# A change to a kernel

A Trainium2 kernel in raw Bass. Each change is traced through the code before it is run; then its result is given, and at the end why.

## The inputs

From the reference program:

~~~python
D_MODEL = 1024
BATCH = 1
SEQ = 512
DEPTH = 2
CHUNK = 64
Q_BLOCK = 128
EPS = 1e-6
NEG_INF = -1e30
MLA_HEADS = 8
QK_NOPE = 64
QK_ROPE = 32
V_HEAD = 64
Q_LORA = 256
KV_LORA = 128
ROPE_THETA = 10000.0
MLA_WIDTH = MLA_HEADS * V_HEAD
POOL_WINDOWS = (2, 4, 8, 16)
POOL_GROUPS = 4
POOL_GROUP_DIM = 64
POOL_WIDTH = POOL_GROUPS * POOL_GROUP_DIM
POOL_MAX_WIN = 16
SGU_BLOCK = 128
SGU_GROUPS = 4
SGU_GROUP_DIM = 64
SGU_WIDTH = SGU_GROUPS * SGU_GROUP_DIM
CONV_K = 3
CONV_WIDTH = 256
N_BRANCH = 4
D_FF = ((8 * D_MODEL + 3 * 256 - 1) // (3 * 256)) * 256
IN_SIZES = (Q_LORA, KV_LORA, QK_ROPE, POOL_WIDTH, SGU_WIDTH, SGU_WIDTH,
            CONV_WIDTH, CONV_WIDTH, CONV_WIDTH, N_BRANCH * D_MODEL)
IN_WIDTH = sum(IN_SIZES)
N_A = DEPTH // 2
N_B = DEPTH - N_A
LEFT_CHUNKS = 8
BAND = (LEFT_CHUNKS + 1) * CHUNK
PAD = LEFT_CHUNKS * CHUNK
D_RNN = D_MODEL
LRU_BLOCKS = 8
LRU_BW = D_RNN // LRU_BLOCKS
CONV_W = 4
LRU_C = 8.0
N_HEADS = 16
HEAD_DIM = D_MODEL // N_HEADS
def setup_inputs(seed=0):
    out = dict(first_inputs(seed))
    for name, value in second_inputs(seed + 1).items():
        if name != "x":
            out[name + "_2"] = value
    return out
def setup_inputs(seed=0):
    import zlib
    import numpy as np
    out = dict(_drawn_inputs(seed))
    spreads = {}
    factors = {'g_cq': 6.738,
     'g_ckv': 4.102,
     'a_norm_2': 4.298,
     'a_conv_b_2': 3.94,
     'a_b_gate_2': 8.0,
     'kv_norm_2': 8.0,
     'k_norm_2': 8.0,
     'b_norm_2': 8.0,
     'b_q_norm_2': 8.0,
     'b_rel_bias_2': 8.0}
    for name, (base, spread) in spreads.items():
        noise = np.random.default_rng([zlib.crc32(name.encode()), seed]).standard_normal(out[name].shape)
        drawn = base * np.exp(spread * noise) if base else spread * noise
        out[name] = __import__('jax').numpy.asarray(drawn.astype(out[name].dtype))
    for name, factor in factors.items():
        out[name] = (out[name] * factor).astype(out[name].dtype)
    return out
~~~

## The kernel

This version passes the check below. Parts that the changes do not touch are left out, as marked.

~~~python
import concourse.bass as bass
from concourse import mybir
from contextlib import ExitStack
F32 = mybir.dt.float32
F32R = mybir.dt.float32r
ALU = mybir.AluOpType
ACT = mybir.ActivationFunctionType
AX = mybir.AxisListType
P = 128
S = 512
D = 1024
DT = D // P
SCORE_AT = ((1, 384), (2, 0), (1, 0), (0, 0))
PROBS = 10 * P
# ... lines 15 to 26 left out
U_IN, U_SLOTS, U_YA, U_OUT = 18, 6 * H1 - 1, DT // 2, DT
U_FFN = 2 * FT + DT * len(CHUNKS)
U_LAYER = U_IN + U_SLOTS + U_YA + U_OUT + U_FFN
QK0, UV1 = 14, 17
N_OUT1, N_PART = 2 + 4 + 9 * H1 - 2 + DT, 1 + 3 * H1 - 1 + U_YA
H2, HD2 = 16, 64
QUARTERS = 4
U_AIN, U_AGATE, U_AOUT = 16, 2, DT
U_MLP = QUARTERS * 2 * DT
U_K, U_V, U_Q, U_O = DT, 8, DT, DT
U_SECOND = U_AIN + U_AGATE + U_AOUT + U_MLP + U_K + U_V + U_Q + U_O + U_MLP
NU = L1 * U_LAYER + U_SECOND
B2 = L1 * U_LAYER
# ... lines 40 to 45 left out
VCOL, NV = {}, 0
# ... lines 47 to 60 left out
SPLIT, SRC, _at, _src = {}, {}, 0, 0
# ... lines 62 to 66 left out
    SPLIT[_n], SRC[_n] = _at, _src
# ... lines 68 to 70 left out
def build(nc, xT, w_all, vecs, cossin, win_fix, pool_w, sgu_wT, sgu_b, sgu_g, bias2, outT):
    base = (nc.sbuf_base + 31) // 32 * 32
    place = [base]
    def at(name, shape, dt, offset):
        return nc.alloc_sbuf_tensor_at(name, shape, dt, offset=offset)
# ... lines 76 to 80 left out
    KB = 1024
    X = at("X", [P, DT, S], F32, room(16 * KB))
    w_hi = at("w_hi", [P, WSLOTS, UNIT], F32R, room(WSLOTS * 4 * KB))
    ow = room(WSLOTS * 4 * KB)
    w_raw = at("w_raw", [P, WSLOTS, UNIT], F32, ow)
    w_lo = at("w_lo", [P, WSLOTS, UNIT], F32R, ow)
    oh = room(32 * KB)
    H_hi = at("H_hi", [P, DT, S], F32R, oh)
    H_lo = at("H_lo", [P, DT, S], F32R, oh + 16 * KB)
    probs2 = at("probs2", [P, 4, PROBS], F32, oh)
    probsT2 = at("probsT2", [P, 2, 3 * S], F32, oh + 4 * (3 * PROBS + 1280))
    o1 = room(32 * KB)
    A = at("A", [P, 16, S], F32, o1)
    Q1 = at("Q1", [P, DT, S], F32, o1)
    K1 = at("K1", [P, DT, S], F32, o1 + 16 * KB)
    Mp = at("Mp", [P, DT, S], F32, o1)
    G0 = at("G0", [P, DT, S], F32, o1 + 16 * KB)
    M_hi = at("M_hi", [P, DT, S], F32R, o1)
    M_lo = at("M_lo", [P, DT, S], F32R, o1 + 16 * KB)
    gelu_g = at("gelu_g", [P, DT, S], F32, o1)
    rec = at("rec", [P, DT, S], F32, o1 + 16 * KB)
# ... lines 102 to 107 stand in the diff
    C_hi = at("C_hi", [P, 3, S], F32R, o3)
    C_lo = at("C_lo", [P, 3, S], F32R, o3 + 6 * KB)
    Z = at("Z", [P, 2, 528], F32, o3 + 12 * KB)
    ZW = 4224
    SA = at("SA", [P, 2, 528], F32, o3 + 12 * KB + ZW)
    SB = at("SB", [P, 2, 528], F32, o3 + 12 * KB + 2 * ZW)
    Zc = at("Zc", [P, 2, 528], F32, o3 + 17 * KB)
    probs = at("probs", [P, 1280], F32, o3 + 12 * KB)
    probsT = at("probsT", [P, 1280], F32, o3 + 17 * KB)
    V1 = at("V1", [P, 4, S], F32, o3 + 22 * KB)
    Qh = at("Qh", [P, S], F32, room(2 * KB))
    Kh = at("Kh", [P, S], F32, room(2 * KB))
# ... lines 120 to 122 left out
    lru_u = at("lru_u", [P, 4, S], F32, o3 + 18 * KB)
    fa = at("fa", [P, 2, S], F32, o3 + 16 * KB)
    fb = at("fb", [P, 2, S], F32, o3 + 20 * KB)
    V2 = at("V2", [P, 4, D], F32, o3)
    rel_bias = at("rel_bias", [P, H2, 2 * P], F32, o3 + 16 * KB)
    RS2 = at("RS2", [P, S], F32, room(2 * KB))
    RS = at("RS", [P, S], F32, room(2 * KB))
    og = room(6 * KB)
    ACC = at("ACC", [P, S], F32, og)
    SQ = at("SQ", [P, 2, S], F32, og + 2 * KB)
    G = at("G", [P, 3, S], F32, og)
    XS = at("XS", [P, 2, S], F32, room(4 * KB))
    V = at("V", [P, NV], F32, room(NV * 4))
    CS = at("CS", [P, S], F32, room(2 * KB))
# ... lines 137 to 146 left out
    hn = at("hn", [P, 4, 8], F32, room(128))
# ... lines 148 to 150 left out
    with ctx:
        ps = ctx.enter_context(nc.psum_tensor("ps", [P, 8, S], F32))
# ... lines 153 to 155 left out
        w_hi_ready, w_lo_ready, w_used, unit_out = sem("w_hi_ready"), sem("w_lo_ready"), sem("w_used"), sem("unit_out")
        w_lo_half = sem("w_lo_half")
        consts_loaded, consts_made = sem("consts_loaded"), sem("consts_made")
        x_loaded = [sem(f"x_loaded{k}") for k in range(DT)]
# ... lines 160 to 184 left out
        hn_sq, hn_mm, hn_mean, hn_root, hn_inv, hn_row, hn_turned, hn_done = (
            sem("hn_sq"), sem("hn_mm"), sem("hn_mean"), sem("hn_root"), sem("hn_inv"), sem("hn_row"), sem("hn_turned"), sem("hn_done"))
# ... lines 187 to 189 left out
        def v(name, k=0, n=1):
            return V[:, VCOL[name] + k:VCOL[name] + k + n]
# ... lines 192 to 197 left out
            return (3, 0) if u % 2 == 0 else (2, 1)
        def widths(u):
            return [P * (j + 1) for j in tiles_of(u)]
# ... lines 201 to 207 stand in the diff
            y = t[:, m, :].rearrange("p (q c) -> p q c", c=P)
            return y[:, 0:4:3, :] if u % 2 == 0 else y[:, 1:3, :]
        def scaled2(u):
# ... lines 211 to 217 left out
        def first_units(l):
            u = l * U_LAYER
            return dict(win=u, slots=u + U_IN, ya=u + U_IN + U_SLOTS, out=u + U_IN + U_SLOTS + U_YA,
                        ffn=u + U_IN + U_SLOTS + U_YA + U_OUT)
# ... lines 222 to 236 left out
        UAO = B2 + DT + U_AGATE + DT
# ... lines 238 to 241 left out
        UK = UM0 + U_MLP
        UVV = UK + U_K
        UQ = UVV + U_V
# ... lines 245 to 248 left out
        def _(eng):
            eng.dma_start(V[:], vecs).then_inc(consts_loaded, 16)
            eng.dma_start(w_raw[:, 0, :], w_all[0]).then_inc(w_loaded[0], 16)
            for k in range(DT):
                eng.dma_start(X[:, k, :], xT[k * P:(k + 1) * P, :]).then_inc(x_loaded[k], 16)
# ... lines 254 to 261 left out
            for k in range(DT):
                eng.wait_ge(x_done, XDONE["mlp1"] + k + 1)
                eng.dma_start(outT[k * P:(k + 1) * P, :], X[:, k, :]).then_inc(stored, 16)
            eng.wait_ge(stored, 16 * DT)
        @block.gpsimd
        def _(eng):
# ... lines 268 to 296 left out
            for h in range(H2):
                eng.wait_ge(hi_ready, SPLIT["att2"] + h + 1)
# ... lines 299 to 305 left out
        def _(act):
            def split_weights(u, c):
# ... lines 308 to 310 left out
                nc.scalar.activation(w_hi[:, c % WSLOTS, :], w_raw[:, c % WSLOTS, :], ACT.Copy).then_inc(w_hi_ready, 1)
            def tick(u, c=None):
                split_weights(u + AHEAD, (u if c is None else c) + AHEAD)
            def norm_tile(name, src, ready, k, split, dst):
                n, b, pb, t, on_pe = NORMS[name]
                if ready is x_loaded:
                    act.wait_ge(x_loaded[k], 16)
                else:
                    act.wait_ge(ready[0], ready[1] + k + 1)
                if on_pe:
                    nc.scalar.activation(dst(k), src(k), ACT.Copy, scale=v(name, k)).then_inc(hi_ready, 1)
                    if k >= 2:
                        act.wait_ge(sq_summed, pb // 8 * 7 + k - 1)
                    nc.scalar.activation(SQ[:, k % 2, :], src(k), ACT.Square).then_inc(sqp_ready, 1)
# ... lines 325 to 327 left out
                nc.scalar.activation(SQ[:, (b + k) % 2, :], src(k), ACT.Square).then_inc(sq_ready, 1)
                if split:
                    nc.scalar.activation(dst(k), src(k), ACT.Copy, scale=v(name, k)).then_inc(hi_ready, 1)
            def norm(name, src, ready, d, split=None, dst=None, meanwhile=None, by_token=False, after=None):
                n, b, pb, t, on_pe = NORMS[name]
                for k in range(t):
                    norm_tile(name, src, ready, k, split, dst)
                    if after:
                        after(k)
                norm_root(name, d, meanwhile, by_token)
            def norm_root(name, d, meanwhile=None, by_token=False):
# ... lines 339 to 344 left out
                if by_token:
                    nc.scalar.activation(st[:, 1, 8:12], ps[:, 7, 0:4], ACT.Sqrt, bias=v("eps"), scale=1.0 / d).then_inc(std_ready, 1)
                    return
                nc.scalar.activation(SQ[:, 0 if on_pe else (b + t) % 2, :], ps[:, 7, :], ACT.Sqrt, bias=v("eps"), scale=1.0 / d).then_inc(std_ready, 1)
# ... lines 349 to 356 left out
            def split_src(name, t, dst, src):
                for k in range(t):
                    act.wait_ge(src_ready, SRC[name] + k + 1)
                    nc.scalar.activation(dst(k), src(k), ACT.Copy).then_inc(hi_ready, 1)
# ... lines 361 to 368 left out
            def attention(g0, heads):
                def out_hi(g):
                    h = g - g0
                    act.wait_ge(scaled_done, h + 1)
                    nc.scalar.activation(of_tiles(Y_hi, h // 2, h), scaled2(h), ACT.Copy).then_inc(hi_ready, 1)
                for g in range(g0, g0 + heads):
# ... lines 375 to 381 left out
                    nc.scalar.activation(probsT2[:, h % 2, S:2 * S], ps[:, 5, :], ACT.Copy)
                    nc.scalar.activation(probsT2[:, h % 2, 2 * S:3 * S], ps[:, 6, :], ACT.Copy).then_inc(pt_a, 1)
# ... lines 384 to 388 left out
            def conv_hi(l):
                for k in range(2):
                    act.wait_ge(src_ready, SRC[f"conv{l}"] + k + 1)
                    nc.scalar.activation(Y_hi[:, 8 + k, :], XS[:, k, :], ACT.Copy).then_inc(hi_ready, 1)
            def gate(l, h, b):
                dst = G[:, b - 1, :] if b else G0[:, h, :]
                act.wait_ge(g_lin, l * 4 * DT + 4 * h + (b or 4))
                nc.scalar.activation(dst, dst, ACT.Sigmoid).then_inc(sig_done, 1)
            def slot(l, h):
# ... lines 398 to 407 left out
                for j in range(4):
                    w = P * (j + 1)
                    i = nc.scalar.activation(probs[:, off:off + w], score(j, 0, w), ACT.Exp, bias=st[:, g % 2, j:j + 1],
# ... lines 411 to 419 stand in the diff
                gate(l, h, 3)
                act.wait_ge(t_done, g + 1)
                if g and h % 2 == 0:
                    act.wait_ge(pv_done, g)
                nc.scalar.activation(turned1(h)[:, 0:S], ps[:, 0, :], ACT.Copy)
                nc.scalar.activation(turned1(h)[:, S:S + 384], ps[:, 1, 0:384], ACT.Copy).then_inc(pt_a, 1)
# ... lines 426 to 428 left out
                if h % 2:
                    act.wait_ge(pv_done, g + 1)
                    nc.scalar.activation(Y_hi[:, h // 2, :], ps[:, 3, :], ACT.Copy).then_inc(hi_ready, 1)
                tick(U["g"][0])
            def merge_hi(l, m):
# ... lines 434 to 441 stand in the diff
                if l:
                    act.wait_ge(w_used, U["win"])
                    act.wait_ge(lo_ready, SPLIT[f"conv{l - 1}"] + 2)
                    layer_tables()
                    norm(f"pre_mix{l}", lambda k: X[:, k, :], (x_done, XDONE[f"post_ffn{l - 1}"]), D, True, H_dst,
                         after=lambda k: tick(U["win"] + 1) if k == 3 else None)
                else:
                    split_weights(0, 0)
                    for k in range(DT):
# ... lines 451 to 460 stand in the diff
                norm(f"ckv{l}", lambda k: A[:, 2 + k, :], (unit_out, w0 + 2), 128, meanwhile=lambda: (tick(w0 + 5), tick(w0 + 6)))
                split_src(f"ckv{l}", 1, lambda k: C_hi[:, 2, :], xs(0))
                for u in range(w0 + 7, w0 + 10):
                    tick(u)
                act.wait_ge(br_mm, 3 * l + 1)
                for n in range(4):
                    nc.scalar.activation(SQ[:, 0, 0:256], ps[:, 5 + n // 2, (n % 2) * 256:(n % 2) * 256 + 256], ACT.Square,
                                         accum_out=st[:, 0, 8 + n:9 + n]).then_inc(a_chain, 1)
                    act.wait_ge(a_chain, 5 * l + n + 1)
                nc.scalar.activation(st[:, 1, 8:12], st[:, 0, 8:12], ACT.Sqrt, bias=v("eps"), scale=1.0 / 256).then_inc(a_chain, 1)
                act.wait_ge(a_chain, 5 * l + 5)
                tick(w0 + 10)
                tick(w0 + 11)
                act.wait_ge(br_mm, 3 * l + 2)
                for t in range(2):
                    for q in range(2):
                        r = slice(64 * q, 64 * q + 64)
                        i = nc.scalar.activation(Y_hi[r, 4 + t, :], ps[r, POOL_BANK[2 * t + q], :], ACT.Copy,
                                                 scale=V[r, VCOL[f"pool_scale{l}"] + t:VCOL[f"pool_scale{l}"] + t + 1])
                    i.then_inc(hi_ready, 1)
                for u in range(w0 + 12, w0 + 14):
                    tick(u)
                for k in range(2):
                    act.wait_ge(src_ready, SRC[f"sgu{l}"] + k + 1)
                    nc.scalar.activation(Y_hi[:, 6 + k, :], XS[:, k, :], ACT.Copy).then_inc(hi_ready, 1)
                for u in range(w0 + 14, w0 + U_IN):
                    tick(u)
# ... lines 488 to 497 stand in the diff
                    nc.scalar.activation(hn[:, 0, 0:1], ones[:, 0:1], ACT.Sqrt)
                    norm_root(name, D, by_token=True)
# ... lines 500 to 508 stand in the diff
                def ffn(size, off, u0, i, ticked=0, last=False):
                    for j in range(size):
                        e = off + j + l * FT
                        for q in range(2):
                            if 2 * j + q >= ticked:
                                tick(u0 + 2 * j + q if i is None else i * 24 + (u0 + 2 * j + q), u0 + 2 * j + q)
# ... lines 515 to 517 left out
                        act.wait_ge(src_ready, e + (1 + SRC[f"ffn{l}"] - l * FT))
                        nc.scalar.activation(Y_hi[:, j, :], XS[:, j % 2, :], ACT.Copy).then_inc(hi_ready, 1)
                    for m in range(DT):
                        tick(u0 + 2 * size + m if i is None else i * 24 + (u0 + 2 * size + m), u0 + 2 * size + m)
                        if last and m:
                            post_square(f"post_ffn{l}", U["ffn"] + U_FFN - DT, m - 1)
                ffn(8, 0, U["ffn"], 0, 4)
                ffn(8, 0, U["ffn"], 1)
                if l == 0:
                    act.wait_ge(lru_vec, 1)
                    nc.scalar.activation(sp[:, 8:16], sp[:, 0:8], ACT.Exp).then_inc(lru_act, 1)
# ... lines 529 to 537 stand in the diff
                nc.scalar.activation(Y_hi[:, k, :], rec[:, k, :], ACT.Copy).then_inc(hi_ready, 1)
            def gates(q):
                if q % 2:
                    act.wait_ge(w_used, U_GATE[q // 2] + 1)
                else:
                    act.wait_ge(lru_mm, q // 2 + 1)
                for n in (2 * q, 2 * q + 1):
                    b = 4 + 2 * (n % 2)
                    nc.scalar.activation(lru_r[:, n, :], ps[:, b, :], ACT.Sigmoid, bias=v("a_bg", 2 * n))
                    i = nc.scalar.activation(lru_i[:, n, :], ps[:, b + 1, :], ACT.Sigmoid, bias=v("a_bg", 2 * n + 1))
                i.then_inc(lru_sig, 1)
            def tap(k):
                act.wait_ge(unit_out, U_REC[k] + 1)
                nc.scalar.activation(tapped(k), recp[:, k, 3:515], ACT.Identity, bias=v("a_conv_b", k), scale=v("a_conv", 24 + k)).then_inc(rec_tap, 1)
            def tanh(ns):
                act.wait_ge(lru_sig, max(ns) // 2 + 1)
                for n in ns:
                    nc.scalar.activation(lru_t[:, n, :], lru_r[:, n, :], ACT.Tanh, scale=sp[:, 32 + n:33 + n]).then_inc(lru_tanh, 1)
            def decay(ns):
                act.wait_ge(lru_tanh, max(ns) + 1)
                for n in ns:
                    nc.scalar.activation(lru_r[:, n, :], lru_r[:, n, :], ACT.Exp, scale=sp[:, 24 + n:25 + n]).then_inc(lru_exp, 1)
            def square(ns):
                for n in ns:
                    act.wait_ge(lru_exp, n + 1)
                    nc.scalar.activation(spare(n) if n >= 4 else lru_u[:, n, :], lru_r[:, n, :], ACT.Square).then_inc(lru_sq, 1)
# ... lines 564 to 567 left out
            def gelu(n):
                act.wait_ge(gelu_in, n + 1)
                nc.scalar.activation(gelu_g[:, n, :], gelu_g[:, n, :], ACT.Gelu_apprx_tanh).then_inc(gelu_done, 1)
            def lru_hi(k):
                act.wait_ge(src_ready, SRC["lru"] + k + 1)
                nc.scalar.activation(Y_hi[:, k, :], spare(k), ACT.Copy).then_inc(hi_ready, 1)
            tick(B2 + 2)
            for k in range(3):
                tap(k)
            tick(B2 + 3)
            tick(B2 + 4)
            rec_hi(0)
            rec_hi(1)
            tap(3)
            tick(B2 + 5)
            rec_hi(2)
# ... lines 584 to 593 stand in the diff
            rec_hi(6)
            tick(B2 + 8)
            tick(B2 + 9)
            act.wait_ge(lru_vec, 2)
            tanh((0, 1, 2, 3))
            tap(7)
            decay((0, 1, 2, 3))
            tick(B2 + 10)
            rec_hi(7)
            square((0, 1, 2, 3))
            gates(2)
            tick(B2 + 11)
            sqrt((0, 1, 2, 3))
            tick(B2 + 12)
            gates(3)
            tanh((4, 5, 6, 7))
            tick(B2 + 13)
            decay((4, 5, 6, 7))
            tick(B2 + 14)
            square((4, 5, 6, 7))
            tick(B2 + 15)
            sqrt((4, 5, 6, 7))
            tick(B2 + 16)
            for n in range(5):
                gelu(n)
            tick(B2 + 17)
# ... lines 620 to 632 stand in the diff
                x_tile("mlp0", "a_out")(k - 1)
            def mlp(n, U0):
                x_tile(f"mlp{n}", "b_out" if n else "a_out")(DT - 1)
                tick(U0)
                norm_root(f"mlp{n}", D)
                def quarter(i, first, last):
                    for j in range(8):
# ... lines 640 to 645 left out
                        nc.scalar.activation(Y_hi[:, j, :], XS[:, j % 2, :], ACT.Copy).then_inc(hi_ready, 1)
# ... lines 647 to 654 left out
                quarter(QUARTERS - 1, False, True)
            mlp(0, UM0)
            act.dma_start(rel_bias[:], bias2).then_inc(bias_loaded, 16)
# ... lines 658 to 669 stand in the diff
            def head_row(i):
                act.wait_ge(hn_inv, i + 1)
                if i:
                    act.wait_ge(hn_turned, i)
                nc.scalar.activation(XS[:, 0, :].rearrange("p (n d) -> p n d", d=HD2), hn[:, 2, :, None].to_broadcast([P, 8, HD2]), ACT.Copy).then_inc(hn_row, 1)
            act.wait_ge(sq_added, NORMS["mlp1"][1])
            for t in range(8):
                if t:
# ... lines 678 to 684 stand in the diff
            for u in range(UVV + 1, UVV + 8):
                tick(u)
                if u >= UVV + 5:
                    for k in range(2 * (u - UVV - 5), 2 * (u - UVV - 5) + 2):
                        act.wait_ge(w_used, u)
                        nc.scalar.activation(H_hi[:, k, :], X[:, k, :], ACT.Copy, scale=v("b_norm", k)).then_inc(hi_ready, 1)
            act.wait_ge(w_used, UVV + 8)
            for k in (6, 7):
                nc.scalar.activation(H_hi[:, k, :], X[:, k, :], ACT.Copy, scale=v("b_norm", k)).then_inc(hi_ready, 1)
            for t in range(8):
                tick(UQ + t)
# ... lines 696 to 702 stand in the diff
                exps(2 * H1 + h)
            attention(2 * H1, H2)
            for k in range(DT):
# ... lines 706 to 711 left out
        def _(pe):
# ... lines 713 to 717 left out
            def unit(u, c, out, xh, xl, tiles, free, ready=None, squares=None, step=1, made=lo_ready):
                pe.wait_ge(w_lo_ready, u + 1)
                if free is not None:
                    pe.wait_ge(unit_out, free)
                s = c % WSLOTS
                for k in range(tiles):
                    if squares:
                        squares(k)
                    if ready is not None:
                        pe.wait_ge(made, ready + (step * (k + 1)))
                    m = three(out, w_hi[:, s, k * P:(k + 1) * P], w_lo[:, s, k * P:(k + 1) * P], xh(k), xl(k), k == 0, k == tiles - 1)
# ... lines 729 to 735 stand in the diff
                def tile(k):
                    pe.wait_ge(lo_ready, ready + k + 1)
                for k in range(wide):
                    tile(k)
# ... lines 740 to 745 stand in the diff
                    if squares:
                        squares(k)
                for u in range(u0, u0 + n):
                    for k in range(wide, DT):
                        if u == u0:
                            tile(k)
                        m = product(u, k)
                        if u == u0 and squares:
                            squares(k)
                    m.then_inc(w_used, 1)
            Hh, Hl = (lambda k: H_hi[:, k, :]), (lambda k: H_lo[:, k, :])
            Yh, Yl = (lambda k: Y_hi[:, k, :]), (lambda k: Y_lo[:, k, :])
            Mh, Ml = (lambda k: M_hi[:, k, :]), (lambda k: M_lo[:, k, :])
            def gemm(u0, n, xh, xl, tiles=8):
                for u in range(u0, u0 + n):
                    unit(u, u, ps[:, u % 4, :], xh, xl, tiles, u - 3 if u >= 4 else None)
            def square_sum(name):
                n, b, pb, t, on_pe = NORMS[name]
                def one(k):
# ... lines 765 to 767 left out
                    MM(ps[:, 7, :], ones[:], SQ[:, k % 2, :], start=k == 0, stop=k == t - 1).then_inc(sq_summed if k < t - 1 else ssum_ready, 1)
                return one
            def norm(name):
                n, b, pb, t, on_pe = NORMS[name]
                if on_pe:
                    for k in range(t):
                        square_sum(name)(k)
                    return
                pe.wait_ge(sq_added, b + t)
                if n:
                    pe.wait_ge(std_ready, n)
                MM(ps[:, 7, :], ones[:], ACC[:], start=True, stop=True).then_inc(ssum_ready, 1)
# ... lines 780 to 805 left out
            def scores(u):
                m, w = u // 2, widths(u)
                if u % 2 == 0:
                    pe.wait_ge(hn_done, 8 + m + 1)
                if u:
                    pe.wait_ge(s_free, u)
# ... lines 812 to 819 stand in the diff
                n = 0
                for e in range(2):
                    for i in range(4):
# ... lines 823 to 872 left out
            def slot(l, h):
# ... lines 874 to 879 left out
                else:
                    pe.wait_ge(unit_out, first_units(l)["slots"] - 1)
# ... lines 882 to 893 left out
                if h == 0:
                    pe.wait_ge(lo_ready, SPLIT[f"conv{l}"] + 2)
# ... lines 896 to 904 left out
                if h % 2:
                    pe.wait_ge(pt_a, g + 1)
                    pe.wait_ge(pt_v, g + 1)
                    if h > 1:
                        pe.wait_ge(lo_ready, SPLIT[f"att{l}"] + h // 2)
                    values(h - 1)
                gate(0)
            def attended(l):
                for q in range(U_YA):
                    u = first_units(l)["ya"] + q
                    pe.wait_ge(w_lo_ready, u + 1)
                    for e in range(2):
                        o = YA0 + 2 * q + e
                        freed(l, o)
                        for k in range(4):
                            if q == 0 and e == 0:
                                pe.wait_ge(lo_ready, SPLIT[f"att{l}"] + k + 1)
# ... lines 922 to 925 left out
            for l in range(L1):
                U = first_units(l)
                w0 = U["win"]
                if l:
                    together(w0, 3, Hh, Hl, SPLIT[f"pre_mix{l}"], square_sum(f"pre_mix{l}"))
# ... lines 931 to 939 stand in the diff
                gemm(w0 + 7, 3, Hh, Hl)
                pe.wait_ge(unit_out, w0 + 8)
                for n in range(4):
# ... lines 943 to 946 left out
                gemm(w0 + 10, 2, Hh, Hl)
# ... lines 948 to 954 left out
                gemm(w0 + 12, 1, Hh, Hl)
# ... lines 956 to 961 left out
                gemm(w0 + 13, 1, Hh, Hl)
                pe.wait_ge(lo_ready, SPLIT[f"pool{l}"] + 2)
                project(l, w0 + QK0, 0)
                gemm(w0 + a_unit(14), 2, Hh, Hl)
                u = w0 + UV1
# ... lines 967 to 983 left out
                def ffn(size, u0, i, e, first=0):
# ... lines 985 to 998 left out
            def gelu_unit(n):
                if n < 4:
                    pe.wait_ge(unit_out, U_REC[4 + (n - B2) % 4] + 1)
# ... lines 1002 to 1004 left out
            def gates(q):
                u = U_GATE[q // 2]
                pe.wait_ge(w_lo_ready, u + 1)
                if q:
                    pe.wait_ge(lru_sig, q)
                else:
                    pe.wait_ge(std_ready, NORMS["a_norm"][0] + 1)
                    pe.wait_ge(src_ready, SRC["rec"] + 4)
                for n in (2 * q, 2 * q + 1):
                    pe.wait_ge(lo_ready, SPLIT["rec"] + n + 1)
                    for e in range(2):
                        c0 = (2 * (n % 4) + e) * P
                        m = three(ps[:, 4 + 2 * (n % 2) + e, :], w_hi[:, u % 4, c0:c0 + P], w_lo[:, u % 4, c0:c0 + P], Y_hi[:, n, :], Y_lo[:, n, :], True, True)
                m.then_inc(w_used if q % 2 else lru_mm, 1)
# ... lines 1019 to 1046 left out
            def head_sums(i):
                pe.wait_ge(hn_sq, i + 1)
# ... lines 1049 to 1062 left out
            def between(i, at=4):
                def one(k):
                    if k == at:
                        if i % 8 >= 2:
                            head_turn(i - 2)
                        if i % 8:
                            head_sums(i - 1)
                return one
# ... lines 1071 to 1077 left out
            for t in range(1, 8):
                if t >= 4:
                    pe.wait_ge(hn_sq, t - 3)
                unit(UK + t, UK + t, ps[:, t % 4, :], Hh, Hl, 8, UK + t - 3 if t < 4 else None, squares=between(t))
            for half in range(2):
                for q in range(4):
                    u = UVV + 4 * half + q
                    pe.wait_ge(w_lo_ready, u + 1)
                    if q == 0:
                        if half == 0:
                            pe.wait_ge(hn_sq, 6)
# ... lines 1089 to 1104 left out
                            m = MM(o, H_lo[:, 2 * q + k, t], wh, start=False, stop=last)
                    m.then_inc(w_used, 1)
            for t in range(8):
                if t == 0:
# ... lines 1109 to 1124 stand in the diff
            gemm(UO + 1, DT - 1, Yh, Yl)
            mlp(1, UM1)
        @block.vector
        def _(dve):
# ... lines 1129 to 1145 left out
            def out_of(u):
                dve.sem_inc(unit_out, 1)
            def add_squares(name, k):
                n, b, pb, t, on_pe = NORMS[name]
                dve.wait_ge(sq_ready, b + k + 1)
                if k == 0:
                    i = VE.tensor_copy(ACC[:], SQ[:, (b + k) % 2, :])
# ... lines 1153 to 1160 left out
            def lo_gain(split, k, src, gain, hi, lo):
                dve.wait_ge(hi_ready, SPLIT[split] + k + 1)
                VE.scalar_tensor_tensor(lo, src, gain, f(hi), ALU.mult, ALU.subtract).then_inc(lo_ready, 1)
                dve.wait_ge(lo_ready, SPLIT[split] + k + 1)
# ... lines 1165 to 1172 left out
            def post_norm(p, name, then, split):
# ... lines 1174 to 1180 left out
                for k in range(DT):
                    VE.tensor_tensor(X[:, k, :], X[:, k, :], XS[:, k % 2, :], ALU.add).then_inc(x_done, 1)
# ... lines 1183 to 1187 left out
            def scaled_out(u, dst):
                dve.wait_ge(w_used, u + 1)
                VE.tensor_tensor(dst, ps[:, u % 4, :], RS[:], ALU.mult).then_inc(unit_out, 1)
                dve.wait_ge(unit_out, u + 1)
            def copy_out(u, dst):
                dve.wait_ge(w_used, u + 1)
                VE.tensor_copy(dst, ps[:, u % 4, :]).then_inc(unit_out, 1)
                dve.wait_ge(unit_out, u + 1)
            def moved(h):
                g = 2 * H1 + h
                dve.wait_ge(s_ready, g + 1)
                if h >= 4:
                    dve.wait_ge(t_done, g - 3)
                w, hs = widths(h), slice(2 * (h // 2), 2 * (h // 2) + 2)
                link(VE.tensor_copy(kept_pair(h, 0)[:, :, 0:w[0] - 2 * P], ps[:, 0:2, S - w[0]:2 * P]))
                link(VE.scalar_tensor_tensor(kept_pair(h, 0)[:, :, w[0] - 2 * P:w[0]], ps[:, 0:2, 2 * P:S], 1.0, rel_bias[:, hs, :], ALU.mult, ALU.add))
                VE.scalar_tensor_tensor(kept_pair(h, 1), ps[:, 2:4, S - w[1]:S], 1.0, rel_bias[:, hs, 2 * P - w[1]:2 * P], ALU.mult, ALU.add).then_inc(s_free, 1)
                dve.wait_ge(s_free, h + 1)
            def maxima(h):
                g = 2 * H1 + h
                for s in range(2):
                    link(VE.tensor_reduce(st[:, g % 2, 8 + 2 * s:10 + 2 * s], kept_pair(h, s), AX.X, ALU.max))
                VE.tensor_scalar(st[:, g % 2, 0:4], st[:, g % 2, 8:12], -1.0, None, ALU.mult).then_inc(max_ready, 1)
                dve.wait_ge(max_ready, g + 1)
# ... lines 1212 to 1218 left out
            def attention(heads):
                def scaled(h):
                    dve.wait_ge(pv_done, 2 * H1 + h + 1)
                    if h >= 2:
                        dve.wait_ge(lo_ready, SPLIT["att2"] + h - 1)
# ... lines 1224 to 1247 left out
            def freed(last=False):
                dve.sem_inc(out_free, 1)
                if last:
                    dve.sem_inc(unit_out, 1)
# ... lines 1252 to 1261 left out
            def gate(l, h, b):
                u, o = slot_units(l, h)["g"][b], slot_outs(h)["g"][b]
                dst = G[:, b - 1, :] if b else G0[:, h, :]
                dve.wait_ge(w_used, u + 1)
                VE.tensor_tensor(dst, ps[:, bank(o), :], RS[:], ALU.mult).then_inc(g_lin, 1)
# ... lines 1267 to 1332 left out
            def lo_of(split, k, dst, src, hi):
                dve.wait_ge(hi_ready, SPLIT[split] + k + 1)
                VE.tensor_tensor(dst, src, f(hi), ALU.subtract).then_inc(lo_ready, 1)
                dve.wait_ge(lo_ready, SPLIT[split] + k + 1)
            dve.wait_ge(consts_loaded, 16)
            for l in range(L1):
                U = first_units(l)
                w0 = U["win"]
# ... lines 1341 to 1393 left out
                for t in range(2):
                    dve.wait_ge(hi_ready, SPLIT[f"pool{l}"] + t + 1)
# ... lines 1396 to 1402 left out
                    dve.wait_ge(lo_ready, SPLIT[f"pool{l}"] + t + 1)
# ... lines 1404 to 1416 left out
                dve.wait_ge(w_used, w0 + UV1 + 1)
# ... lines 1418 to 1431 left out
                def ffn(size, u0, i, off, lk, last=False):
# ... lines 1433 to 1435 left out
                    for j in range(size):
                        dve.wait_ge(w_used, at_(u0 + 2 * j + 1))
                        VE.tensor_tensor(fa[:, j % 2, :], ps[:, (u0 + 2 * j) % 4, :], RS[:], ALU.mult).then_inc(f_lin, 1)
                        dve.wait_ge(f_lin, e_(l * FT + off + j + 1))
                        dve.sem_inc(unit_out, 1)
                        dve.wait_ge(w_used, at_(u0 + 2 * j + 2))
                        dve.wait_ge(f_act, e_(l * FT + off + j + 1))
                        lk(VE.tensor_tensor(XS[:, j % 2, :], fb[:, j % 2, :], ps[:, (u0 + 2 * j + 1) % 4, :], ALU.mult))
                        dve.sem_inc(unit_out, 1)
                        VE.tensor_tensor(XS[:, j % 2, :], XS[:, j % 2, :], RS[:], ALU.mult).then_inc(src_ready, 1)
                        k0 = SPLIT[f"ffn{l}"] + off + j + 1
                        dve.wait_ge(src_ready, e_(SRC[f"ffn{l}"] + off + j + 1))
# ... lines 1448 to 1450 left out
                    for m in range(8):
                        c = u0 + 2 * size + m
                        dve.wait_ge(w_used, at_(c + 1))
                        if i == 0:
                            VE.tensor_copy(Dn[:, m, :], ps[:, c % 4, :]).then_inc(unit_out, 1)
                        else:
                            VE.tensor_tensor(Dn[:, m, :], Dn[:, m, :], ps[:, c % 4, :], ALU.add).then_inc(unit_out, 1)
                        dve.wait_ge(unit_out, at_(c + 1))
# ... lines 1459 to 1477 left out
            def rec_out(k):
                dve.wait_ge(w_used, U_REC[k] + 1)
                VE.tensor_tensor(recp[:, k, 3:515], ps[:, (B2 + k) % 4, :], RS[:], ALU.mult).then_inc(unit_out, 1)
                dve.wait_ge(unit_out, U_REC[k] + 1)
                if k == 6:
                    dve.sem_inc(unit_out, 1)
# ... lines 1484 to 1491 left out
            def gelu_out(n):
                dve.wait_ge(w_used, U_GELU[n] + 1)
                VE.tensor_tensor(gelu_g[:, n, :], ps[:, n % 4, :], RS[:], ALU.mult).then_inc(gelu_in, 1)
                dve.wait_ge(gelu_in, n + 1)
                dve.sem_inc(unit_out, 1)
                if n == 1:
                    dve.sem_inc(unit_out, 1)
# ... lines 1499 to 1506 left out
            def recur(n):
                dve.wait_ge(lru_root, n + 1)
                drive = spare(n) if n >= 4 else lru_i[:, n, :]
                link(VE.tensor_tensor(drive, lru_i[:, n, :], root_of(n), ALU.mult))
                link(VE.tensor_tensor_scan(lru_t[:, n, :], lru_r[:, n, :], drive, 0.0, ALU.mult, ALU.add))
            def product(n):
                dve.wait_ge(gelu_done, n + 1)
                VE.tensor_tensor(spare(n), lru_t[:, n, :], gelu_g[:, n, :], ALU.mult).then_inc(src_ready, 1)
                dve.wait_ge(src_ready, SRC["lru"] + n + 1)
                if n:
                    lru_lo(n - 1)
# ... lines 1518 to 1520 left out
            for k in range(3):
                rec_out(k)
            conv(0)
            conv(1)
            rec_out(3)
            rec_lo(0)
            conv(2)
            rec_lo(1)
# ... lines 1529 to 1541 stand in the diff
            rec_out(7)
            rec_lo(6)
            conv(7)
            gelu_out(0)
# ... lines 1546 to 1548 left out
            gelu_out(1)
            gated(2)
            for n in range(4):
                recur(n)
            gelu_out(2)
            gated(3)
            gelu_out(3)
            for n in range(4, 8):
# ... lines 1557 to 1576 stand in the diff
                VE.tensor_tensor(X[:, k, :], X[:, k, :], ps[:, u % 4, :], ALU.add).then_inc(x_done, 1)
                dve.wait_ge(x_done, XDONE[name] + k + 1)
                dve.sem_inc(unit_out, 1)
            for k in range(8):
                add_to_x(UAO + k, k, "a_out")
                add_squares("mlp0", k)
                x_lo("mlp_in0", "mlp0", k)
            def mlp(n, U0):
                link(root(f"mlp{n}", RS[:]))
                def ups(i, lk):
                    for j in range(8):
                        dve.wait_ge(f_act, i * 8 + (L1 * FT + n * 32 + j + 1))
                        dve.sem_inc(unit_out, 1)
                        k0 = SPLIT[f"mlp{n}"] + j + 1
# ... lines 1591 to 1596 left out
                def body(i, lk):
                    ups(i, lk)
                    for m in range(8):
                        c = U0 + 8 + m
                        dve.wait_ge(w_used, i * 16 + (c + 1))
                        VE.tensor_tensor(X[:, m, :], X[:, m, :], ps[:, c % 4, :], ALU.add).then_inc(unit_out, 1)
                        dve.wait_ge(unit_out, i * 16 + (c + 1))
# ... lines 1604 to 1620 left out
            def head_mean(i):
                dve.wait_ge(hn_mm, i + 1)
                VE.scalar_tensor_tensor(hn[:, 0, :], ps[:, 7, 0:8], 1.0 / HD2, hn[:, 3, :], ALU.mult, ALU.add).then_inc(hn_mean, 1)
                dve.wait_ge(hn_mean, i + 1)
            def head_inverse(i):
# ... lines 1626 to 1628 left out
                VE.reciprocal(hn[:, 2, :], hn[:, 1, :]).then_inc(hn_inv, 1)
                dve.wait_ge(hn_inv, i + 1)
            def head_scaled(i, dst, gain):
                dve.wait_ge(hn_turned, i + 1)
                VE.scalar_tensor_tensor(dst, dst, v(gain), ps[:, 6, :], ALU.mult, ALU.mult).then_inc(hn_done, 1)
                dve.wait_ge(hn_done, i + 1)
                dve.sem_inc(unit_out, 1)
            def head(i):
                if i >= 8:
                    head_scaled(i, Q1[:, i - 8, :], "q_norm")
                else:
                    head_scaled(i, K1[:, i, :], "k_norm")
            for t in range(1, 8):
                if t >= 2:
                    head(t - 2)
                head_mean(t - 1)
                head_inverse(t - 1)
            head(6)
            head_mean(7)
            head_inverse(7)
            head(7)
# ... lines 1650 to 1655 left out
            def v_out(half):
                for q in range(3):
                    dve.sem_inc(unit_out, 1)
                for i_ in range(4):
                    link(VE.tensor_scalar(V2[:, i_, half * S:(half + 1) * S], ps[:, V_BANK[half][i_], :], st[:, 0, 8 + i_:9 + i_], None, ALU.mult))
                dve.sem_inc(unit_out, 1)
            dve.wait_ge(w_used, UVV + 4)
            v_out(0)
            for k in range(8):
                x_lo("b_norm", "b_norm", k)
            dve.wait_ge(w_used, UVV + 8)
            v_out(1)
            for t in range(1, 8):
                if t >= 2:
# ... lines 1670 to 1686 stand in the diff
                add_squares("mlp1", k)
                x_lo("mlp_in1", "mlp1", k)
            mlp(1, UM1)
def lay_out(inp):
# ... lines 1691 to 1697 left out
    def unit(parts):
        u = np.zeros((P, UNIT), np.float32)
        at = 0
        for b in parts:
            u[:, at:at + b.shape[1]] = b
            at += b.shape[1]
        units.append(u)
# ... lines 1705 to 1707 left out
    for l in range(L1):
        w = inp["w_in"][l]
        unit(column(w, cols(0))), unit(column(w, cols(P))), unit(column(w, cols(256))), unit(column(w, kr))
        def head(h):
            c = h * QK + np.r_[0:96, 80:96, 64:80]
            unit(column(inp["w_uq"][l], c, range(2)) + [inp["w_ukv"][l][:, cols(h * P)]])
# ... lines 1714 to 1788 left out
    for half in range(2):
        for t in range(2):
            win = (2, 4, 8, 16)[2 * t + half]
# ... lines 1792 to 1811 left out
~~~

## The check

Each version is built for the chip and then run in the instruction-level simulator with its race detector on. The run must end, and the outputs must be finite and agree with the reference within bounds. A version can fail by a data race, a semaphore race, a deadlock, NaN or inf, wrong values, a read of memory that it has not written, or a refusal by the build. The simulator fills memory that was never written with NaN and refuses most reads of bytes that still belong to an earlier tile.

## Change 1, to the kernel above

~~~diff
--- before.py
+++ after.py
@@ -102,6 +102,8 @@
     oy = room(40 * KB)
     Y_hi = at("Y_hi", [P, 10, S], F32R, oy)
     Y_lo = at("Y_lo", [P, 10, S], F32R, oy + 20 * KB)
+    early = at("early", [P, 2, PROBS], F32, oy + 8 * KB)
+    early2 = at("early2", [P, PROBS], F32, oy + 28 * KB)
     lru_r = at("lru_r", [P, DT, S], F32, oy)
     lru_i = at("lru_i", [P, DT, S], F32, oy + 20 * KB)
     o3 = room(30 * KB)
@@ -201,7 +203,8 @@
         def kept(u, s, e0, n=1):
             w = widths(u)
             c = (2 * w[0] if s else 0) + e0 * w[s]
-            return probs2[:, u % 4, c:c + n * w[s]]
+            t = early[:, u, :] if u < 2 else early2 if u == 2 else probs2[:, u % 4, :]
+            return t[:, c:c + n * w[s]]
         def kept_pair(u, s):
             return kept(u, s, 0, 2).rearrange("p (e c) -> p e c", e=2)
         def of_tiles(t, m, u):
@@ -411,9 +414,9 @@
                                              scale=QK ** -0.5, accum_out=st[:, g % 2, 4 + j:5 + j])
                     off += w
                 i.then_inc(exp_done, 1)
+                tick(U["g"][2])
                 if h == 0:
                     conv_hi(l)
-                tick(U["g"][2])
                 gate(l, h, 1)
                 tick(U["g"][3])
                 gate(l, h, 2)
@@ -434,8 +437,10 @@
                 act.wait_ge(merged, l * DT + m + 1)
                 nc.scalar.activation(M_hi[:, m, :], XS[:, m % 2, :], ACT.Copy).then_inc(merged_hi, 1)
             act.wait_ge(consts_loaded, 16)
+            nc.scalar.activation(hn[:, 0, 0:1], v("eps"), ACT.Copy)
             for l in range(L1):
                 U = first_units(l)
+                w0 = U["win"]
                 def layer_tables():
                     for dst, src in ((poolw, pool_w), (sguw, sgu_wT), (sgub, sgu_b), (sgug, sgu_g)):
                         act.dma_start(dst[:], src[l]).then_inc(layer_loaded, 16)
@@ -451,10 +456,9 @@
                         act.wait_ge(x_loaded[k], 16)
                         nc.scalar.activation(H_hi[:, k, :], X[:, k, :], ACT.Copy, scale=v("pre_mix0", k)).then_inc(hi_ready, 1)
                     split_weights(1, 1)
-                    norm("pre_mix0", lambda k: X[:, k, :], x_loaded, D, meanwhile=layer_tables,
+                    norm("pre_mix0", lambda k: X[:, k, :], x_loaded, D, meanwhile=lambda: (tick(w0 + 1), tick(w0 + 2), layer_tables()),
                          after=lambda k: tick(U["win"]) if k == 3 else None)
-                w0 = U["win"]
-                for u in range(w0 + 2 if l else w0 + 1, w0 + 4):
+                for u in range(w0 + 2 if l else w0 + 3, w0 + 4):
                     tick(u)
                 norm(f"cq{l}", lambda k: A[:, k, :], (unit_out, w0), 256, True, lambda k: C_hi[:, k, :], lambda: tick(w0 + 4))
                 act.wait_ge(cq_root, l + 1)
@@ -488,10 +492,11 @@
                 for h in range(H1):
                     slot(l, h)
                 gate(l, H1 - 1, 0)
-                for m, u in enumerate((U["ya"], U["ya"] + 1, U["ya"] + 2, None, U["ya"] + 3, None, U["out"], None)):
+                for m, u in enumerate((U["ya"], U["ya"] + 1, U["ya"] + 2, None, U["ya"] + 3, None, None, None)):
                     if u is not None:
                         tick(u)
                     merge_hi(l, m)
+                tick(U["out"])
                 def post_square(name, u0, k):
                     norm_tile(name, lambda k: Dn[:, k, :], (unit_out, u0), k, None, None)
                 def post_root(name):
@@ -500,9 +505,9 @@
                 for k in range(1, U_OUT):
                     tick(U["out"] + k)
                     post_square(f"post_mix{l}", U["out"], k - 1)
-                tick(U["ffn"])
                 norm_tile(f"post_mix{l}", lambda k: ps[:, (U["out"] + k) % 4, :], (w_used, U["out"]), DT - 1, None, None)
                 post_root(f"post_mix{l}")
+                tick(U["ffn"])
                 norm(f"pre_ffn{l}", lambda k: X[:, k, :], (x_done, XDONE[f"post_mix{l}"]), D, True, H_dst, after=lambda k: tick(U["ffn"] + 1) if k == 3 else None)
                 tick(U["ffn"] + 2)
                 tick(U["ffn"] + 3)
@@ -529,9 +534,9 @@
                     act.wait_ge(lru_act, 1)
                     nc.scalar.activation(sp[:, 16:24], sp[:, 8:16], ACT.Ln, bias=1.0).then_inc(lru_act, 1)
                 ffn(6, 16, U["ffn"] + 48, None, 0, True)
-                tick((l + 1) * U_LAYER)
                 post_square(f"post_ffn{l}", U["ffn"] + U_FFN - DT, DT - 1)
                 post_root(f"post_ffn{l}")
+                tick((l + 1) * U_LAYER)
             norm("a_norm", lambda k: X[:, k, :], (x_done, XDONE["post_ffn1"]), D, True, H_dst, after=lambda k: tick(B2 + 1) if k == 3 else None)
             def rec_hi(k):
                 act.wait_ge(src_ready, SRC["rec"] + k + 1)
@@ -584,10 +589,10 @@
             tap(4)
             tick(B2 + 6)
             rec_hi(3)
+            tap(5)
+            gates(0)
+            tick(B2 + 7)
             rec_hi(4)
-            gates(0)
-            tap(5)
-            tick(B2 + 7)
             rec_hi(5)
             tap(6)
             gates(1)
@@ -620,13 +625,11 @@
             lru_hi(0)
             gelu(5)
             lru_hi(1)
+            gelu(6)
+            tick(UAO)
             lru_hi(2)
-            tick(UAO)
-            gelu(6)
-            lru_hi(3)
-            lru_hi(4)
             gelu(7)
-            for k in (5, 6, 7):
+            for k in range(3, DT):
                 lru_hi(k)
             for k in range(1, DT):
                 tick(UAO + k)
@@ -658,12 +661,12 @@
             x_tile("kv_norm", "mlp0")(DT - 1)
             tick(UK)
             norm_root("kv_norm", D, by_token=True)
-            def head_raw(i, u, dst, scale):
+            def head_raw(i, u, b, dst, scale):
                 act.wait_ge(w_used, u + 1)
                 if i >= 2:
                     act.wait_ge(hn_mm, i - 1)
-                nc.scalar.activation(SQ[:, i % 2, :], ps[:, u % 4, :], ACT.Square)
-                nc.scalar.activation(dst, ps[:, u % 4, :], ACT.Copy, scale=scale).then_inc(hn_sq, 1)
+                nc.scalar.activation(SQ[:, i % 2, :], ps[:, b, :], ACT.Square)
+                nc.scalar.activation(dst, ps[:, b, :], ACT.Copy, scale=scale).then_inc(hn_sq, 1)
             def head_root(i):
                 act.wait_ge(hn_mean, i + 1)
                 nc.scalar.activation(hn[:, 1, :], hn[:, 0, :], ACT.Sqrt).then_inc(hn_root, 1)
@@ -678,7 +681,7 @@
                     tick(UK + t)
                     head_root(t - 1)
                     head_row(t - 1)
-                head_raw(t, UK + t, K1[:, t, :], 1.0)
+                head_raw(t, UK + t, (UK + t) % 4, K1[:, t, :], 1.0)
             tick(UVV)
             head_root(7)
             head_row(7)
@@ -696,7 +699,7 @@
                 if t:
                     head_root(8 + t - 1)
                     head_row(8 + t - 1)
-                head_raw(8 + t, UQ + t, Q1[:, t, :], HD2 ** -0.5)
+                head_raw(8 + t, UQ + t, 4 + t % 2, Q1[:, t, :], HD2 ** -0.5)
             head_root(15)
             head_row(15)
             for h in range(3):
@@ -729,7 +732,7 @@
                 m.then_inc(w_used, 1)
             def together(u0, n, xh, xl, ready, squares, wide=5, late=0):
                 pe.wait_ge(w_lo_ready, u0 + n - (1 if late else 0))
-                pe.wait_ge(unit_out, u0 + n - 4)
+                pe.wait_ge(unit_out, u0 + n - 4 - (1 if late else 0))
                 def product(u, k):
                     s = u % WSLOTS
                     return three(ps[:, s, :], w_hi[:, s, k * P:(k + 1) * P], w_lo[:, s, k * P:(k + 1) * P], xh(k), xl(k), k == 0, k == DT - 1)
@@ -740,6 +743,7 @@
                     for u in range(u0, u0 + n - (1 if k < late else 0)):
                         if late and k == late and u == u0 + n - 1:
                             pe.wait_ge(w_lo_ready, u0 + n)
+                            pe.wait_ge(unit_out, u0 + n - 4)
                             for q in range(late):
                                 product(u, q)
                         product(u, k)
@@ -812,8 +816,6 @@
                 for s, j in enumerate(tiles_of(u)):
                     for e in range(2):
                         r = slice(64 * e, 64 * e + 64)
-                        if u == 0 and s == 1 and e == 1:
-                            pe.wait_ge(hn_sq, 16)
                         i = MM(ps[:, 2 * s + e, S - w[s]:S], Q1[r, m, j * P:(j + 1) * P], K1[r, m, 0:w[s]], start=True, stop=True)
                 i.then_inc(s_ready, 1)
             def turn_pair(u):
@@ -931,9 +933,9 @@
                     gemm(w0 + 3, 2, Hh, Hl)
                 else:
                     unit(w0, w0, ps[:, w0 % 4, :], Hh, Hl, 8, None, SPLIT[f"pre_mix{l}"])
-                    gemm(w0 + 1, 1, Hh, Hl)
+                    gemm(w0 + 1, 2, Hh, Hl)
                     norm("pre_mix0")
-                    gemm(w0 + 2, 3, Hh, Hl)
+                    gemm(w0 + 3, 2, Hh, Hl)
                 norm(f"cq{l}")
                 gemm(w0 + 5, 2, Hh, Hl)
                 norm(f"ckv{l}")
@@ -1109,16 +1111,15 @@
                     pe.wait_ge(unit_out, UVV + 4)
                 elif t == 1:
                     pe.wait_ge(unit_out, UVV + 8)
-                elif t >= 4:
-                    pe.wait_ge(hn_sq, 8 + t - 3)
-                unit(UQ + t, UQ + t, ps[:, t % 4, :], Hh, Hl, 8, None, SPLIT["b_norm"] if t == 0 else None, squares=between(8 + t))
+                else:
+                    pe.wait_ge(hn_sq, 8 + t - 1)
+                unit(UQ + t, UQ + t, ps[:, 4 + t % 2, :], Hh, Hl, 8, None, SPLIT["b_norm"] if t == 0 else None, squares=between(8 + t))
+                if 3 <= t < 6:
+                    scores(t - 3)
             head_turn(14)
-            pe.wait_ge(hn_sq, 15)
-            scores(0)
+            pe.wait_ge(hn_sq, 16)
             head_sums(15)
-            scores(1)
             head_turn(15)
-            scores(2)
             pe.wait_ge(hn_done, 16)
             attention(2 * H1, H2)
             unit(UO, UO, ps[:, UO % 4, :], Yh, Yl, 8, UO - 3, SPLIT["att2"], step=2)
@@ -1529,13 +1530,13 @@
             rec_out(4)
             conv(3)
             rec_lo(2)
+            rec_out(5)
             conv(4)
-            rec_out(5)
             rec_lo(3)
             conv(5)
             rec_lo(4)
+            rec_out(6)
             gated(0)
-            rec_out(6)
             rec_lo(5)
             conv(6)
             gated(1)
@@ -1557,20 +1558,17 @@
                 spread(n)
             gelu_out(4)
             recur(4)
-            product(0)
             recur(5)
             gelu_out(5)
+            product(0)
+            recur(6)
             product(1)
-            recur(6)
+            gelu_out(6)
+            recur(7)
             product(2)
-            recur(7)
-            gelu_out(6)
-            product(3)
-            product(4)
-            product(5)
             gelu_out(7)
-            product(6)
-            product(7)
+            for n in range(3, DT):
+                product(n)
             lru_lo(7)
             def add_to_x(u, k, name):
                 dve.wait_ge(w_used, u + 1)
@@ -1670,17 +1668,14 @@
                     head(8 + t - 2)
                 head_mean(8 + t - 1)
                 head_inverse(8 + t - 1)
+                if 4 <= t < 7:
+                    moved(t - 4)
+                    maxima(t - 4)
             head(14)
-            moved(0)
             head_mean(15)
             head_inverse(15)
-            maxima(0)
-            moved(1)
-            maxima(1)
+            head(15)
             inverse(0)
-            head(15)
-            moved(2)
-            maxima(2)
             attention(H2)
             for k in range(8):
                 add_to_x(UO + k, k, "b_out")
~~~

### Trace

1. Hunks in order.
- `early` is placed at oy+8 KB and `early2` at oy+28 KB, and `kept` sends heads 0, 1 and 2 there.
- In `slot`, `tick(U["g"][2])` moves ahead of `conv_hi`.
- A one-column ACT copy into `hn` is added, and `w0` is set earlier.
- Layer 0 ticks w0+1 and w0+2 inside `norm`, and PE runs units 0 to 2 before `norm`.
- `tick(U["out"])`, `tick(U["ffn"])` and the next layer's tick move later.
- The recurrent taps, gates and `rec_out` are reordered, as are the gelu, product and `recur` calls.
- `head_raw` takes a bank. The Q units use banks 4 and 5, with `hn_sq` waits of 8+t-1.
- `together` with `late` splits its `unit_out` wait.
- `scores(0..2)` move behind Q units 3, 4 and 5. `moved` and `maxima` 0..2 move to DVE trips 4, 5 and 6, and the `hn_sq` 16 wait inside `scores` goes.

2. Is `early` inside dead bytes? PROBS is 1280 floats, 5120 bytes. `early` covers oy+8192 to oy+18432, which is Y_hi tiles 4 to 8. `early2` covers Y_lo tiles 4 to 6. The first attention writes to Y_hi go to `h // 2`, so tile 4 is reached at head 8, long after heads 0 to 2. The earlier Y readers are mlp0's matmuls, and its outputs feed X, from which K and Q come. Head 0 needs columns 0 to 2*(512+128)=1280, an exact fit. Head 1 needs 2*(384+256)=1280. The old home, `probs2`, lies on H_hi, which the Q units still read; the new one avoids that overlap.

3. Layer 0 start. `split_weights(0,0)` and `(1,1)` followed by `tick(w0)` imply AHEAD 2. Tick w0 makes unit 2, and ticks 1 and 2 make units 3 and 4. Units 1 and 2 have no `free` wait and write banks 1 and 2. `norm` writes bank 7. Unit 4 waits `unit_out` 1, produced after the root, whose matmul PE issues before unit 3. There is no cycle. The added `hn` copy reads V after `consts_loaded`, and later `hn` writers come far behind it.

4. `together(..., late)`: the first wait covers the n-1 units issued at once. The last unit's bank is first written by `product(u, q)`, which stands right after `pe.wait_ge(unit_out, u0 + n - 4)`. That closes it.

5. Delayed ticks: `post_root` depends on squares and PE's ssum matmul, which need no ffn weights. `tick(U["out"])` makes out+2, and out+0 and out+1 come from ticks ya+2 and ya+3. For `tick(U["g"][2])` before `conv_hi`, the place of PE's conv wait among the gate units is partly left out, so no finding is drawn.

6. Recurrent part. DVE runs `rec_out(5)`, `conv(4)`, `rec_lo(3)`, `conv(5)`, `rec_lo(4)`, `rec_out(6)`. ACT runs `tap(5)`, `gates(0)`, `rec_hi(4)`, `rec_hi(5)`, `tap(6)`. `tap(5)` needs only `rec_out(5)`, `rec_lo(4)` needs `rec_hi(4)`, and `tap(6)` needs `rec_out(6)`. All are reachable. Gelu: `product(1)` calls `lru_lo(0)`, fed by `lru_hi(0)`. `product(2)` needs `lru_hi(1)`, ahead of `gelu(6)` on ACT. `product(3)` needs `lru_hi(2)`, ahead of `gelu(7)`. None needs a later DVE step.

7. Q banks. Unit t reuses the bank of t-2, whose `head_raw(8+t-2)` raises `hn_sq` to 8+t-1, exactly the new wait. For t=2 that is 9, and for t=7 it is 14. Bank 4 at t=0 waits `unit_out` UVV+4. V_BANK is left out, but half 0 starts at `hn_sq` 6 while K tiles 6 and 7 hold banks 2 and 3, which fits 4 and 5 belonging to half 0. Scores write banks 0 to 3, apart from Q banks 4 and 5, turn bank 6 and sum bank 7. The removed `hn_sq` 16 wait guarded the old bank 3 and is not needed.

8. Can the interleaving hang? PE after unit 4 waits `s_free` 1. DVE trip 4 does `head(10)`, `head_mean(11)`, `head_inverse(11)`, `moved(0)`. `head(10)` needs the turn at k=4 of unit 4, already issued, and `head_inverse(11)` needs ACT's `head_root(11)`, which precedes `head_raw(12)`. `moved(0)` needs `scores(0)`, issued after unit 3. Trips 5 and 6 repeat this. No cycle.

9. Now the statistics. `maxima(h)` writes `st[:, g % 2, 0:4]` with g = 2*H1+h, so heads 0 and 2 share slot 0. ACT runs `exps` for h = 0..2 only after `head_row(15)`, which waits `hn_inv` 16. DVE raises that in `head_inverse(15)`, after trip 6 with `maxima(2)`. So does `exps` of head 0 still find its own maxima? No: head 2's negated maxima are already in slot 0. The old order ran `maxima(2)` after `inverse(0)`, hence after head 0's exps. This clobber is ordered, and a common shift cancels in softmax unless it overflows or underflows, which the gains of 8 on `k_norm` and `b_q_norm` make likely.

10. The second half of that slot: the printed first-layer pattern puts sums into `st[:, g % 2, 4 + j]` through `accum_out`. The body of `exps` is left out, but it must use the same two-deep `st`. The old DVE order `maxima(0)`, `maxima(1)`, `inverse(0)`, `maxima(2)` made `max_ready` of head 2 also mean that `inverse(0)` had read slot 0. After the change `max_ready` is already 2*H1+3 before ACT reaches `exps` of head 0. The loop prints nothing between `for h in range(3):` and `exps(2 * H1 + h)`. DVE runs `head(15)`, which waits `hn_turned` 16, and then `inverse(0)`. ACT can reach head 2's accumulator write meanwhile. Engines run independently unless a semaphore joins them, as the Trainium skill's architecture overview says, so ACT's write to slot 0 and DVE's read of head 0's sums are unordered. Only a hidden wait on the inverse inside `exps` could close this.

11. Weighing: banks, weight ticks and the new buffers hold as far as printed. The removed edge is `inverse(0)` before `maxima(2)`, and two-deep `st` now has three heads in flight. The forecast is a data race on the `st` slot shared by heads 0 and 2. The overwritten maxima, with possible inf or NaN, are the second candidate.

Verdict before the run: it fails with a data race (chance of passing: 13 in 100).

### Result

The version produced NaN or inf.

~~~text
NonfiniteError: dt.float32@early_68_set:[[2560, 128], [1, 512]]_acted has 9 nonfinite elements, 0.01373291015625%
~~~

## Why change 1 failed

Another version passed the same check. Against the failing version:

~~~diff
--- before.py
+++ after.py
@@ -1670,12 +1670,14 @@
                 head_inverse(8 + t - 1)
                 if 4 <= t < 7:
                     moved(t - 4)
-                    maxima(t - 4)
+                    if t < 6:
+                        maxima(t - 4)
             head(14)
             head_mean(15)
             head_inverse(15)
+            inverse(0)
+            maxima(2)
             head(15)
-            inverse(0)
             attention(H2)
             for k in range(8):
                 add_to_x(UO + k, k, "b_out")
~~~

The message names `early_68_set:[[2560, 128], [1, 512]]_acted`. Partition step 2560 is 2 x 1280, the row of `early`. A width of 512 occurs in `early` only for head 0 (head 1 has 384 and 256), so this is one of head 0's two widest tiles; the message prints no offset to tell which. Nine of 128 x 512 = 65536 elements is 0.0137 %, the printed share. "acted" points to an ACT result, very likely the `Exp`; the body of `exps` is not printed.

`maxima(h)` writes the negated maxima to `st[:, g % 2, 0:4]` with `g = 2 * H1 + h`, so heads 0 and 2 share slot 0. The change calls `maxima(0)`, `maxima(1)` and `maxima(2)` in DVE trips 4, 5 and 6. ACT starts `exps` only after `head_row(15)`, which waits for `hn_inv` 16, raised in `head_inverse(15)` after trip 6. Head 0 is therefore always exponentiated with head 2's maxima. Where its own score lies far enough above those, fp32 exp overflows.

`if t < 6:` and `maxima(2)` after `inverse(0)` put the second use of slot 0 behind head 0's. `inverse(0)` very likely waits for head 0's sums (its body is not printed), and the passing run bears out that this cures the fault. The code decides this, and its semaphores fix the same order on a chip, so a chip would be harmed too (not run).

The trace in hindsight. Step 9 reached the cause: "head 2's negated maxima are already in slot 0". Step 11 then put it second and forecast a data race. The overwrite is fixed by the `hn_inv` 16 wait on every schedule, and it strikes `exps` of head 0, the first consumer. Step 10's race is between head 2's accumulator write and the read of slot 0 by `inverse(0)`, and that write is later in the same stream.

Step 9 had also noted that a common shift cancels unless exp overflows or underflows, and had tied that to the factors 8.0 on `k_norm_2` and `b_q_norm_2`; `b_rel_bias_2` carries 8.0 as well. That pointed to NaN or inf before the run.

Step 10's race is not run. The passing version very likely lacks it, because `maxima(2)` follows `inverse(0)` there, provided `exps` waits for `max_ready`, which is not printed. The trace's other counts hold when redone.

To carry over. When score statistics are computed earlier to overlap another phase, count the heads between the write of the maxima and their use in `Exp` against the depth of `st`. An ordered overwrite that makes its first consumer produce NaN or inf outranks a possible race further on.
